# A change to a kernel

A Trainium2 kernel in raw Bass. Each change is traced through the code before it is run; then its result is given, and at the end why.

## The inputs

From the reference program:

~~~python
D_MODEL = 1024
BATCH = 1
SEQ = 512
DEPTH = 4
CHUNK = 64
N_MIXERS = 3
CONV_A_WIDTH = 31
CONV_C_WIDTH = 3
SGU_BLOCK = 128
SGU_HEADS = 8
SGU_WIDTH = 2 * D_MODEL
SGU_GROUP = SGU_WIDTH // SGU_HEADS
D_FF = -(-8 * D_MODEL // (3 * 256)) * 256
D_PLE = 256
ALPHA = (2 * DEPTH) ** 0.25
BETA = (8 * DEPTH) ** -0.25
LN_EPS = 1e-5
N_A = (DEPTH + 2) // 3
N_B = (DEPTH + 1) // 3
N_C = DEPTH // 3
kernel_name = "interleaved_conv_sgu_shortconv_deepnorm_trunk"
_drawn_inputs = setup_inputs
def setup_inputs(seed: int = 0) -> dict:
    key = jax.random.key(seed)
    ks = jax.random.split(key, 32)
    f32 = jnp.float32
    def nrm(k, shape, scale):
        return jax.random.normal(k, shape, f32) * scale
    D, E = D_MODEL, SGU_WIDTH
    return {
        "x": nrm(ks[0], (BATCH, SEQ, D), 1.0),
        "p": nrm(ks[1], (DEPTH, BATCH, SEQ, D_PLE), 1.0),
        "a_w_pw1": nrm(ks[2], (N_A, D, 2 * D), D ** -0.5),
        "a_b_pw1": nrm(ks[3], (N_A, 2 * D), 0.02),
        "a_w_dw": nrm(ks[4], (N_A, CONV_A_WIDTH, D), CONV_A_WIDTH ** -0.5),
        "a_b_dw": nrm(ks[5], (N_A, D), 0.02),
        "a_ln_g": 1.0 + nrm(ks[6], (N_A, D), 0.02),
        "a_ln_b": nrm(ks[7], (N_A, D), 0.02),
        "a_w_pw2": nrm(ks[8], (N_A, D, D), BETA * D ** -0.5),
        "b_w_in": nrm(ks[9], (N_B, D, 2 * E), D ** -0.5),
        "b_b_in": nrm(ks[10], (N_B, 2 * E), 0.02),
        "b_ln_g": 1.0 + nrm(ks[11], (N_B, E), 0.02),
        "b_ln_b": nrm(ks[12], (N_B, E), 0.02),
        "b_w_s": nrm(ks[13], (N_B, SGU_HEADS, SGU_BLOCK, SGU_BLOCK), SGU_BLOCK ** -0.5),
        "b_b_s": 1.0 + nrm(ks[14], (N_B, SGU_HEADS, SGU_BLOCK), 0.02),
        "b_w_out": nrm(ks[15], (N_B, E, D), BETA * E ** -0.5),
        "c_w_in": nrm(ks[16], (N_C, D, 3 * D), D ** -0.5),
        "c_w_conv": nrm(ks[17], (N_C, CONV_C_WIDTH, D), CONV_C_WIDTH ** -0.5),
        "c_w_out": nrm(ks[18], (N_C, D, D), BETA * D ** -0.5),
        "ln1_g": 1.0 + nrm(ks[19], (DEPTH, D), 0.02),
        "ln1_b": nrm(ks[20], (DEPTH, D), 0.02),
        "ln2_g": 1.0 + nrm(ks[21], (DEPTH, D), 0.02),
        "ln2_b": nrm(ks[22], (DEPTH, D), 0.02),
        "ffn_w_gate": nrm(ks[23], (DEPTH, D, D_FF), D ** -0.5),
        "ffn_w_up": nrm(ks[24], (DEPTH, D, D_FF), D ** -0.5),
        "ffn_w_down": nrm(ks[25], (DEPTH, D_FF, D), BETA * D_FF ** -0.5),
        "ple_w_gate": nrm(ks[26], (DEPTH, D, D), D ** -0.5),
        "ple_w_proj": nrm(ks[27], (DEPTH, D_PLE, D), D_PLE ** -0.5),
        "ple_norm_g": 1.0 + nrm(ks[28], (DEPTH, D), 0.02),
    }
def setup_inputs(seed=0):
    import zlib
    import numpy as np
    out = dict(_drawn_inputs(seed))
    spreads = {}
    factors = {'a_b_pw1': 8.0,
     'a_b_dw': 8.0,
     'a_ln_g': 54.896,
     'a_ln_b': 55.532,
     'b_b_in': 8.0,
     'b_ln_g': 64.0,
     'b_ln_b': 64.0,
     'b_b_s': 64.0,
     'ple_norm_g': 3.228,
     'ln1_g': 3.374,
     'ln1_b': 3.429,
     'ln2_g': 3.327,
     'ln2_b': 3.459}
    for name, (base, spread) in spreads.items():
        noise = np.random.default_rng([zlib.crc32(name.encode()), seed]).standard_normal(out[name].shape)
        drawn = base * np.exp(spread * noise) if base else spread * noise
        out[name] = __import__('jax').numpy.asarray(drawn.astype(out[name].dtype))
    for name, factor in factors.items():
        out[name] = (out[name] * factor).astype(out[name].dtype)
    return out
~~~

## The kernel

This version passes the check below. Parts that the changes do not touch are left out, as marked.

~~~python
from contextlib import ExitStack
import concourse.bass as bass
from concourse import mybir
ALU = mybir.AluOpType
ACT = mybir.ActivationFunctionType
F32 = mybir.dt.float32
F32R = mybir.dt.float32r
P = 128
BANK = 512
D_MODEL = 1024
SEQ = 512
DEPTH = 4
CHUNK = 64
X_PIECES = ((0, 1), (1, 1), (2, 2), (4, 2), (6, 2))
TAPS_A = 31
# ... lines 16 to 28 stand in the diff
SGU_HEADS = 8
SGU_WIDTH = 2 * D_MODEL
# ... lines 31 to 34 left out
DT = D_MODEL // P
FT = D_FF // P
# ... lines 37 to 39 left out
UK = 2
RING = 6
TILES = 4
LEAD = 4
HALF = SEQ // 2
SKEW = 4
AHEAD = RING - SKEW
class Group:
    def __init__(self, stage, index, g, unit, units, mark):
        self.stage, self.index, self.g, self.unit, self.units, self.mark = stage, index, g, unit, units, mark
        self.tail_g, self.whole = g, None
# ... lines 51 to 54 left out
    def end(self):
        return self.mark + self.units - 1 + TILES
class Stage:
    def __init__(self, kind, layer, k_tiles):
        self.kind, self.layer, self.k_tiles = kind, layer, k_tiles
        self.groups = []
        self.src0 = self.gate0 = self.prod0 = self.norm = self.apply = self.out0 = None
def plan():
    stages, freed = [], {}
    at = {"unit": 0, "g": 0, "mark": 0, "x": DT, "gate": 0, "prod": 0, "halves": 0, "apply": 0, "whole": 0}
    def stage(kind, layer, k_tiles, n_groups, source=DT, skip=None, first=0):
# ... lines 66 to 105 left out
    def write(s, tiles=DT):
        s.out0 = at["x"]
        at["x"] += tiles
    for layer in range(DEPTH):
# ... lines 110 to 149 left out
ROW_TILES = -(-N_ROWS // P)
N_ROW_DMAS = sum((ROW0[_name] + _n * DT - 1) // P - ROW0[_name] // P + 1 for _name, _n in ROW_LIST)
def trunk(nc, ins, out):
    stages, totals, freed = plan()
# ... lines 154 to 157 left out
    with ctx:
# ... lines 159 to 167 left out
        w_hi, _ = sb("w_hi", RING * UK * BANK, F32R)
        xf, _ = sb("xf", DT * SEQ)
        a_hi, a_at = sb("a_hi", DT * SEQ, F32R)
        a_lo, _ = sb("a_lo", DT * SEQ, F32R)
# ... lines 172 to 174 left out
        h_hi, h_at = sb("h_hi", FT * SEQ, F32R)
        h_lo, _ = sb("h_lo", FT * SEQ, F32R)
        h_f32 = also("h_f32", 2 * FT * SEQ, F32, h_at)
        tmp, _ = sb("tmp", 6 * SEQ)
        mean, mean_at = sb("mean", SEQ)
        var, _ = sb("var", SEQ)
# ... lines 181 to 184 left out
        prm, _ = sb("prm", ROW_TILES * P)
        ident, _ = sb("ident", P)
        ones, _ = sb("ones", P)
        ones_r, _ = sb("ones_r", P, F32R)
        small, _ = sb("small", 128)
        assert base[0] <= nc.sbuf_usable_end, (base[0], nc.sbuf_usable_end)
        psum = ctx.enter_context(nc.psum_tensor("psum", [P, 8 * BANK], F32))
        raw_u = [raw[:, r * UK * BANK:(r + 1) * UK * BANK] for r in range(RING)]
        hi_u = [w_hi[:, r * UK * BANK:(r + 1) * UK * BANK] for r in range(RING)]
        lo_u = [w_lo[:, r * UK * BANK:(r + 1) * UK * BANK] for r in range(RING)]
        def tiles(t, m, n=1, width=SEQ):
            return t[:, m * width:(m + n) * width]
        def tile3(t, m, n, width=SEQ):
            return tiles(t, m, n, width).rearrange("p (n s) -> p n s", n=n)
        def many(ap, n):
            return ap.rearrange("p (o w) -> p o w", o=1).broadcast_to([P, n, ap.shape[1]])
        def bank(g, j, n=1):
            b = (g % 2) * TILES + j
            return psum[:, b * BANK:(b + n) * BANK]
# ... lines 204 to 235 left out
        HL = FT
# ... lines 237 to 239 left out
        CONV_Y = HL + 8
        PROJ, PROJ_SQ = DT, 0
        V_BIAS, ROW_SUM, B_S, W_T, W_S = HL + 10, HL + 14, HL + 16, HL + 18, HL + 20
# ... lines 243 to 249 left out
        SPLIT_HIGH = (CONV_Y + DT) * SEQ
        N_LOW = (HL * SEQ - SPLIT_LOW) // CW
# ... lines 252 to 258 stand in the diff
                return mean_var[:, 0:CW]
            if slot < N_LOW:
                at = SPLIT_LOW + slot * CW
                return h_hi[:, at:at + CW]
            at = SPLIT_HIGH - HL * SEQ + (slot - N_LOW) * CW
            return h_lo[:, at:at + CW]
        def by_phase(ap):
            return ap.rearrange("p (v q) -> p q v", q=2)
        def phased(ap):
# ... lines 268 to 279 stand in the diff
            return t[:, at:at + TILE_ROWS]
# ... lines 281 to 288 stand in the diff
            return tiles(tmp, n % 2), tiles(tmp, 2 + n % 2)
        def prm_taps(s):
            c = ROW0["a_w_dw"] + s.layer // 3 * TAPS_A * DT
            return prm[:, c:c + TAPS_A * DT]
        taps_hi = h_lo[:, TAPS_AT:TAPS_AT + TAPS_A * DT]
        taps_lo = h_f32[:, HL * SEQ + TAPS_AT + TAPS_A * DT:HL * SEQ + TAPS_AT + 2 * TAPS_A * DT]
        def diag(k, part):
            n, per = 2 * k + part, DT * SEQ // P
# ... lines 297 to 303 stand in the diff
            if f < MIX_FIRST:
                return tiles(h_lo, ROW_SUM - HL + f)
            return tiles(h_hi, f - MIX_FIRST) if f < MIX_FIRST + DT else tiles(h_lo, f - MIX_FIRST - DT)
# ... lines 307 to 313 stand in the diff
            return tile3(a_f32, TT * half, TT)[:, :, c:c + n * P]
        def out_bank(m):
            return stages[-1].groups[0 if m < TILES + 2 else 1].g, m % TILES if m < TILES else m % 2
        def out_psum(m0, n, t0=0, n_t=TT):
            g, c = out_bank(m0)
            return bank(g, t0, n_t).rearrange("p (t d) -> p t d", t=n_t)[:, :, c * P:(c + n) * P]
        used = []
# ... lines 321 to 326 stand in the diff
            return next(s for s in stages if s.kind == "ffn_in" and s.layer == layer)
# ... lines 328 to 333 stand in the diff
        x_hi_ready = sem("x_hi_ready")
# ... lines 335 to 365 left out
        diag_ready = sem("diag_ready")
# ... lines 367 to 371 left out
        conv_sums = sem("conv_sums")
# ... lines 373 to 380 stand in the diff
        proj_freed = sem("proj_freed")
# ... lines 382 to 426 left out
            def add(self, ins_):
                ins_.then_inc(self.s, 1)
                self.n += 1
            def settle(self, back=0):
                if self.n > back:
                    self.eng.wait_ge(self.s, self.n - back)
        def w_src(stage):
            L, k = stage.layer, stage.kind
            view = lambda ap: ap.rearrange("(a p) n -> p a n", p=P)
            if k == "conv_in":
                return view(ins["a_w_pw1"][L // 3]), ((0, 256), (D_MODEL, 256))
            if k == "sgu_u":
                return view(ins["b_w_in"][0]), ((0, 512),)
            if k == "sgu_v":
                return view(ins["b_w_in"][0]), ((SGU_WIDTH, 512),)
            if k == "short_in":
                return view(ins["c_w_in"][0]), ((D_MODEL, 256), (2 * D_MODEL, 256))
            if k == "short_gate":
                return view(ins["c_w_in"][0]), ((0, 512),)
            if k == "mixer_out":
                w = (ins["a_w_pw2"][L // 3], ins["b_w_out"][0], ins["c_w_out"][0])[L % 3]
                return view(w), ((0, 512),)
            if k == "ffn_out":
                return view(ins["ffn_w_down"][L]), ((0, 512),)
            if k == "ple_proj":
                return view(ins["ple_w_proj"][L]), ((0, 512),)
# ... lines 453 to 458 stand in the diff
                if u >= RING:
                    sp.wait_ge(*slot_freed(u))
# ... lines 461 to 478 stand in the diff
                sp.dma_start(x_in.rearrange("p (t d) -> p t d", t=TT)[:, :, columns],
                             ins["x"][0].rearrange("(t p) d -> p t d", p=P)[:, :, columns]).then_inc(x_landed[c], 16)
            def turn_phases(s, n):
                made, whole = turned(n)
                sp.wait_ge(phase_out, len(PHASED) * (s.layer // 3) + n + 1)
# ... lines 484 to 491 stand in the diff
                for name, n in ROW_LIST:
                    ap = ins[name]
                    ap = ap.rearrange("a b n -> (a b n)") if len(ap.shape) == 3 else ap.rearrange("a n -> (a n)")
                    rows = ap.rearrange("(r c) -> r c", c=P)
                    r, end = ROW0[name], ROW0[name] + n * DT
                    while r < end:
                        k = min(end, (r // P + 1) * P) - r
                        sp.dma_start(h_f32[r % P:r % P + k, CONV_Y * SEQ + (r // P) * P:CONV_Y * SEQ + (r // P + 1) * P],
                                     rows[r - ROW0[name]:r - ROW0[name] + k, :]).then_inc(row_landed, 16)
# ... lines 501 to 503 left out
            for s in stages:
                for grp in s.groups:
                    for ku in range(grp.units):
# ... lines 507 to 516 left out
                        if u + 1 < len(x_landed):
                            load_x(u + 1)
# ... lines 519 to 525 stand in the diff
                            sp.wait_ge(pe_done, s.groups[0].mark)
                            sp.dma_start(tiles(h_f32, V_BIAS, 4), ins["b_b_in"][0:1, SGU_WIDTH:2 * SGU_WIDTH]
                                         .broadcast_to([P, SGU_WIDTH])).then_inc(sgu_landed, 16)
                            sp.dma_start(tiles(h_f32, B_S, 2), ins["b_b_s"].rearrange("a h t -> a (h t)")
                                         .broadcast_to([P, SGU_HEADS * SGU_BLOCK])).then_inc(sgu_landed, 16)
                            sp.dma_start(tiles(h_f32, W_S, 2).rearrange("p (h s) -> p h s", h=SGU_HEADS),
                                         ins["b_w_s"][0].rearrange("h t s -> t h s")).then_inc(sgu_landed, 16)
            for part, (m0, n) in enumerate(OUT_PARTS):
                sp.wait_ge(*((out_copied, part + 1) if part < 2 else (out_last, 2)))
# ... lines 535 to 538 left out
        def _(pool):
# ... lines 540 to 544 left out
            pool.memset(rep, 0.0).then_inc(const_ready, 1)
            pool.wait_ge(const_ready, 4)
            for r in range(2):
                pool.affine_select(out=rep, in_=rep, compare_op=ALU.not_equal, fill=1.0,
# ... lines 549 to 554 stand in the diff
            def turn_x(m):
                pe.wait_ge(x_landed[next(c for c, (m0, n) in enumerate(X_PIECES) if m0 <= m < m0 + n)], 16)
                if m >= TILES:
                    pe.wait_ge(xf_ready, m - TILES + 1)
                for t in range(TT):
                    last = pe.transpose(bank(1, m % TILES)[:, t * P:(t + 1) * P],
                                        x_in[:, t * D_MODEL + m * P:t * D_MODEL + (m + 1) * P], ident[:, :])
                last.then_inc(x_t_done, 1)
# ... lines 563 to 581 left out
            def unit_by_k(s, grp, ku, waits, last=None, between=None):
                slot, by_token = (grp.unit + ku) % RING, s.kind == "sgu_v"
                first = grp.unit == 0
# ... lines 585 to 628 left out
            def source(s, k):
# ... lines 630 to 634 left out
                if s.kind == "mixer_out" and s.layer % 3 == 1:
                    _, t, m = u_tile(k)
# ... lines 637 to 650 left out
            def phase_tap(s, n, e):
                at = e % 2 * (CW // 2) + e // 2
                for w, x in ((0, 1), (1, 0), (0, 0)):
# ... lines 654 to 660 stand in the diff
                x_hi, x_lo = (conv_split(len(PHASED), part)[:, h * HALF + k:h * HALF + k + HALF] for part in range(2))
                pe.matmul(o, diag(k, 0), x_lo, start=(k == 0), stop=False)
# ... lines 663 to 683 stand in the diff
                        if n == len(PHASED) - 1 and e == CENTRE_AT:
                            take_half(s.taps_g + 1)
                            centre(s)
                    last.then_inc(taps_done, 1)
                pe.wait_ge(conv_lo_ready, len(SPLIT_TILES) * (c + 1))
                pe.wait_ge(phase_out, len(PHASED) * c + len(PHASED) - 1)
                for h in range(2):
                    o = hcol(taps_bank(s, h), h)
                    for part, (k0, k1) in enumerate(LAST_PARTS):
                        if h == 0:
                            pe.wait_ge(diag_ready, n_diags * c + n_diag + part + 1)
                        for k in range(k0, k1):
                            last = last_tap(k, o, h)
# ... lines 697 to 705 left out
            def stats_half(s, h):
# ... lines 707 to 714 left out
                last = pe.matmul(sum_z, ones[:, :], hcol(tiles(tmp, 5), h), start=True, stop=(h == 0))
                if h == 1:
                    pe.wait_ge(z_added, s.norm + 1)
                    for j in range(2):
                        last = pe.matmul(sum_z, ones[:, :], hcol(tiles(pair_sums, j), h), start=False, stop=(j == 1))
# ... lines 720 to 730 left out
            def starts(grp, k, j, h):
                first = k == (UK * (grp.units - SKEW) if grp.whole is not None else 0)
# ... lines 733 to 862 left out
            def turn_mix(s):
                take_half(s.table_g)
                pe.wait_ge(sgu_landed, 48)
                for h in range(SGU_HEADS):
                    last = pe.transpose(bank(s.table_g, 0, 2)[:, h * P:(h + 1) * P],
                                        tiles(h_f32, W_S, 2)[:, h * P:(h + 1) * P], ident[:, :])
                last.then_inc(ws_t_done, 1)
            def mix_rows(s):
                pe.wait_ge(ws_t_ready, 1)
                for i in range(2):
                    last = pe.matmul(bank(s.table_g, 2 + i), ones[:, :], tiles(h_f32, W_T + i), start=True, stop=True)
                last.then_inc(rowsum_done, 1)
            def mix(s, q):
# ... lines 876 to 878 left out
                for f in range(TILES * q, TILES * (q + 1)):
                    head = f * P // (SGU_WIDTH // SGU_HEADS)
                    for t in range(TT):
                        last = pe.matmul(bank(g, f % TILES)[:, t * P:(t + 1) * P], v[:, t, f * P:(f + 1) * P],
# ... lines 883 to 929 left out
        def _(act):
            own = Steps(act, act_step)
            def load_first(a, landed):
                view, columns = w_src(stages[0])
                dst = raw_u[0].rearrange("p (a n) -> p a n", a=UK)
                for i, (c, _) in enumerate(columns):
                    act.dma_start(dst[:, a, 256 * i:256 * (i + 1)], view[:, a, c:c + 256]).then_inc(landed, 16)
            load_first(0, first_landed)
# ... lines 938 to 945 stand in the diff
                    split(u)
                split_end[0] = max(end, split_end[0])
            act.copy(ones_r[:, :], ones[:, :]).then_inc(prm_ready, 1)
            act.wait_ge(first_landed, 32)
            act.copy(hi_u[0][:, 0:BANK], raw_u[0][:, 0:BANK]).then_inc(first_hi, 1)
            for m in range(DT):
                if m == 1:
                    act.wait_ge(raw_landed[0], 32)
                    act.copy(hi_u[0][:, BANK:2 * BANK], raw_u[0][:, BANK:2 * BANK]).then_inc(hi_ready, 1)
# ... lines 955 to 961 left out
            act.copy(prm[:, 0:N_ROWS], psum[:, TILES * BANK:TILES * BANK + N_ROWS]).then_inc(prm_ready, 1)
# ... lines 963 to 968 left out
                own.add(act.activation(small[:, 120:121], ones[:, 0:1], ACT.Sqrt))
# ... lines 970 to 979 stand in the diff
                i = u - s.groups[2].unit
                if i == 0:
# ... lines 982 to 987 left out
            def more_blocks(s, n, k0, k1):
                for k in range(k0, k1):
                    block_tap(s, n, k)
            def last_diags(s, part):
                c, m = s.layer // 3, DT - 1
                for k in range(*LAST_PARTS[part]):
                    act.activation(diag(k, 0), ident[:, :], ACT.Copy, scale=col("a_w_dw", c * TAPS_A + k, m))
                    ins_ = act.activation(diag(k, 1), ident[:, :], ACT.Copy, scale=taps_lo[:, k * DT + m:k * DT + m + 1])
                ins_.then_inc(diag_ready, 1)
            def conv_hi(s, i):
                x = conv_x[:, SPLIT_TILES[i], :]
                if i < len(PHASED):
                    act.copy(phased(conv_split(i, 0)), by_phase(x)).then_inc(conv_hi_ready, 1)
                else:
                    act.copy(conv_split(i, 0), x).then_inc(conv_hi_ready, 1)
            def phase_evict(s, n):
                act.wait_ge(taps_done, (len(PHASED) + 2) * (s.layer // 3) + n + 1)
# ... lines 1005 to 1011 stand in the diff
            def conv_begin(s, m, k):
                c = s.layer // 3
                act.activation(tiles(h_f32, CONV_Y + m), conv_x[:, m, k:k + SEQ], ACT.Identity,
                               bias=col("a_b_dw", c, m), scale=col("a_w_dw", c * TAPS_A + k, m)).then_inc(conv_begun, 1)
            def save_centre(s):
                act.wait_ge(centre_done, s.layer // 3 + 1)
                act.activation(mean[:, :], bank(s.taps_g + 1, 0), ACT.Copy, scale=2.0).then_inc(centre_saved, 1)
# ... lines 1019 to 1117 left out
            def epilogue(s, grp):
# ... lines 1119 to 1121 left out
                if s.kind == "conv_in":
                    for i in range(2):
                        act.wait_ge(pe_done, grp.tile(2 + i))
# ... lines 1125 to 1127 left out
                    if grp.index == 0:
                        act.copy(taps_hi, prm_taps(s)).then_inc(taps_hi_ready, 1)
                    if grp.index == 3:
                        act.wait_ge(pe_done, s.groups[-1].end())
# ... lines 1132 to 1159 stand in the diff
                if s.kind == "short_in":
                    act.wait_ge(pe_done, grp.tile(1))
                    act.copy(tiles(tmp, 2 * (g % 2), 2), bank(g, 0, 2)).then_inc(gate_ready, 1)
                if s.kind == "short_gate":
                    act.wait_ge(prod_ready, s.prod0 + grp.index + 1)
                    for m in range(TILES * grp.index, TILES * (grp.index + 1)):
                        act.copy(tiles(a_hi, m), tiles(h_f32, CONV_Y + m)).then_inc(x_hi_ready, 1)
# ... lines 1167 to 1207 left out
            def mixer_out(s):
                first, last = s.groups
# ... lines 1210 to 1249 left out
            for s in stages:
# ... lines 1251 to 1259 left out
                for grp in s.groups:
                    if s.kind == "conv_in" and grp.index > 0:
                        for u in range(split_end[0], grp.unit + grp.units + LEAD):
# ... lines 1263 to 1269 stand in the diff
                    split_to(grp.unit + grp.units + LEAD)
                    epilogue(s, grp)
            act.wait_ge(out_t_done, 2)
            act.copy(out_sb(*OUT_PARTS[1]), out_psum(*OUT_PARTS[1])).then_inc(out_copied, 1)
            act.wait_ge(out_t_done, 3)
            act.copy(out_sb(*OUT_PARTS[2])[:, 0:2], out_psum(*OUT_PARTS[2], 0, 2)).then_inc(out_last, 1)
        @block.vector
        def _(dve):
# ... lines 1278 to 1282 left out
            def weight_lo(u):
                dve.wait_ge(hi_ready, u + 1)
                dve.tensor_tensor(lo_u[u % RING], raw_u[u % RING], hi_u[u % RING].bitcast(F32), ALU.subtract)\
# ... lines 1286 to 1292 stand in the diff
            def first_weight_lo(a, ready, done):
                dve.wait_ge(ready, 1)
                part = slice(a * BANK, (a + 1) * BANK)
                dve.tensor_tensor(lo_u[0][:, part], raw_u[0][:, part], hi_u[0][:, part].bitcast(F32), ALU.subtract)\
# ... lines 1297 to 1312 left out
            def three(ap, n):
                return ap.rearrange("p (n s) -> p n s", n=n)
# ... lines 1315 to 1318 left out
                dve.tensor_tensor(ysum[:, :], tiles(tmp, 4), tiles(tmp, 5), ALU.add).then_inc(ysum_ready, 1)
            def conv_evict(s, h):
# ... lines 1321 to 1340 stand in the diff
            def conv_sums_of(s):
                c = s.layer // 3
                y = lambda m, n: tiles(h_f32, CONV_Y + m, n)
                sum_z, sum_sq, both = tiles(tmp, 5), tiles(tmp, 4), tiles(tmp, 4, 2)
                dve.wait_ge(centre_saved, c + 1)
                dve.tensor_tensor(three(y(0, 4), 4), three(y(0, 4), 4), many(mean[:, :], 4), ALU.subtract).then_inc(z_ready, 1)
                own.settle()
                dve.wait_ge(phase_placed, 2 * (c + 1))
                own.add(dve.tensor_tensor(three(y(4, 2), 2), three(y(4, 2), 2), many(mean[:, :], 2), ALU.subtract))
                own.add(dve.tensor_tensor(y(7, 1), y(7, 1), mean[:, :], ALU.subtract))
                dve.wait_ge(z_ready, 6 * c + 1)
# ... lines 1352 to 1358 stand in the diff
                own.add(dve.tensor_tensor(tiles(h_f32, 0, 2), tiles(h_f32, 0, 2), tiles(h_f32, 2, 2), ALU.add))
                dve.wait_ge(z_ready, 6 * c + 4)
                own.settle(back=1)
# ... lines 1362 to 1399 left out
            def conv_lo(s, i):
                dve.wait_ge(conv_hi_ready, len(SPLIT_TILES) * (s.layer // 3) + i + 1)
                lo, x, hi = conv_split(i, 1), conv_x[:, SPLIT_TILES[i], :], conv_split(i, 0).bitcast(F32)
                if i < len(PHASED):
                    lo, x, hi = phased(lo), by_phase(x), phased(hi)
                dve.tensor_tensor(lo, x, hi, ALU.subtract).then_inc(conv_lo_ready, 1)
# ... lines 1406 to 1482 left out
                dve.scalar_tensor_tensor(hcol(var, h), hcol(half_bank(s, h, 1), h if s.kind == "conv_in" else 0), EPS, hcol(var, h),
                                         ALU.add, ALU.subtract).then_inc(half_var, 1)
# ... lines 1485 to 1618 left out
            def convolve(s, m0, w_name, w0, first, end, taps, bias, fresh=True, lo_end_at=0):
                begun = s.kind == "conv_in" and m0 > 0 and fresh
                if begun:
                    dve.wait_ge(conv_begun, 3 * (s.layer // 3) + 2)
                for k in range(first, end):
                    if k > first and (k - first) % 3 == 0:
                        lo_to(min(lo_end[0] + 1, lo_end_at))
                    for m in (m0, m0 + 1) if k > first or not begun else ():
                        x = conv_x[:, m, PAD - taps + 1 + k:PAD - taps + 1 + k + SEQ]
                        y = tiles(h_f32, CONV_Y + m)
                        w = col(w_name, w0 + k, m)
                        own.settle(back=1)
                        if k == first and fresh and bias is not None:
                            own.add(dve.tensor_scalar(y, x, w, col(bias, s.layer // 3, m), ALU.mult, ALU.add))
                        elif k == first and fresh:
                            own.add(dve.tensor_scalar(y, x, w, None, ALU.mult))
                        else:
                            own.add(dve.scalar_tensor_tensor(y, x, w, y, ALU.mult, ALU.add))
            def tap_alone(s, m, k, y, fresh=False):
                x, w = conv_x[:, m, k:k + SEQ], col("a_w_dw", s.layer // 3 * TAPS_A + k, m)
                if fresh:
# ... lines 1640 to 1652 stand in the diff
                for i in range(2):
                    m = 2 * grp.index + i
                    ins_ = dve.scalar_tensor_tensor(conv_x[:, m, PAD:PAD + SEQ], bank(grp.g, i),
                                                    col("a_b_pw1", 2 * (s.layer // 3), m), tiles(gate, i),
                                                    ALU.add, ALU.mult)
# ... lines 1658 to 1676 left out
            def epilogue(s, grp):
# ... lines 1678 to 1692 left out
                if s.kind == "conv_in":
                    y = lambda m, n: tiles(h_f32, CONV_Y + m, n)
                    w = ("a_w_dw", s.layer // 3 * TAPS_A)
                    if grp.index == 0:
# ... lines 1697 to 1700 left out
                        ahead = s.groups[3].unit + s.groups[3].units + LEAD
# ... lines 1702 to 1704 left out
                    if grp.index == 2:
                        gated_input(s, s.groups[2])
                        ahead = s.groups[3].unit + s.groups[3].units + LEAD
# ... lines 1708 to 1710 left out
                        conv_lo(s, 1)
                        lo_more()
                        convolve(s, 0, *w, 24, TAPS_A, TAPS_A, "a_b_dw", fresh=False, lo_end_at=ahead)
                        own.settle()
# ... lines 1715 to 1729 stand in the diff
                        for k in range(TAPS_PE + 1, TAPS_A):
                            own.settle()
                            tap_alone(s, DT - 1, k, tiles(h_f32, CONV_Y + DT - 1))
                        conv_sums_of(s)
                        conv_norm(s)
                if s.kind == "short_gate":
                    own.settle()
                    y4 = tiles(h_f32, CONV_Y + TILES * grp.index, 4)
                    dve.wait_ge(pe_done, grp.end())
# ... lines 1739 to 1855 left out
    arrays, ins = {}, {}
# ... lines 1857 to 1859 left out
        ins[name] = nc.dram_tensor(f"in_{name}_dram", a.shape, mybir.dt.from_np(a.dtype), kind="ExternalInput").ap()
# ... lines 1861 to 1864 left out
~~~

## The check

Each version is built for the chip and then run in the instruction-level simulator with its race detector on. The run must end, and the outputs must be finite and agree with the reference within bounds. A version can fail by a data race, a semaphore race, a deadlock, NaN or inf, wrong values, a read of memory that it has not written, or a refusal by the build. The simulator fills memory that was never written with NaN and refuses most reads of bytes that still belong to an earlier tile. The race detector takes semaphore waits and drains, with what follows from them, as order. Queue order serves between TensorE's matmuls and transposes, except in the row-tile case below; on another engine it does not order a compute instruction's write after an earlier compute instruction's read, whatever the distance. It also counts as data races, when nothing orders them, two engines on one PSUM bank and 32-partition quadrant, reads included; two matmuls from different row tiles of one tiling mode into one bank and quadrant; and two Pool instructions in which different Q7 cores both read or both write the same 16 partitions, the cores being counted from each operand's start partition. A wait on an engine's compute instruction covers its earlier compute instructions. Most reads of SBUF or PSUM bytes last written under another tensor's name are refused, padding included.

## Change 1, to the kernel above

~~~diff
--- before.py
+++ after.py
@@ -16,13 +16,11 @@
 TAPS_C = 3
 TAPS_PE = 27
 LAST_PARTS = ((0, 9), (9, 14), (14, 18), (18, 22), (22, 25), (25, TAPS_PE))
-DIAGS_TO_CENTRE = 4
-DIAGS_TO_EVICT = 5
+PARTS_TO_EVICT = 4
 TAPS_LAST = 9
 CENTRE_AT = 24
-K_SHARED = 6
-SHARED = 2
-PHASED = ((4, 0), (5, 0), (3, K_SHARED), (6, 0))
+PHASED = (4, 5, 6)
+ADD_LAG = 2
 TILE_ROWS = P // 2
 DIAGS_A_UNIT = 6
 SGU_BLOCK = 128
@@ -252,7 +250,7 @@
         N_SPLIT = 2 * len(PHASED) + 1
         TAPS_AT = SPLIT_HIGH + (N_SPLIT - N_LOW) * CW - HL * SEQ
         assert TAPS_AT + 2 * TAPS_A * DT <= HL * SEQ and 2 * TAPS_PE <= 2 * DT * SEQ // P and CW <= 2 * SEQ
-        SPLIT_TILES = [m for m, _ in PHASED] + [DT - 1]
+        SPLIT_TILES = [*PHASED, DT - 1]
         def conv_split(i, part):
             slot = 2 * i + part - 1
             if slot < 0:
@@ -268,12 +266,9 @@
             return ap.rearrange("p (q v) -> p q v", q=2)
         rep = prm[:, ROW_TILES * P - TILE_ROWS:ROW_TILES * P]
         assert N_ROWS + TILE_ROWS <= ROW_TILES * P
-        SHARED_AT = (TAPS_A + 1) * TILE_ROWS
         def block_at(n, k, part):
             if n < 2:
                 return a_blocks, ((2 * n + part) * (TAPS_A + 1) + TAPS_A - k) * TILE_ROWS
-            if n == SHARED:
-                return (h_hi, h_lo)[part], SHARED_AT + (k - K_SHARED) * TILE_ROWS
             return (h_hi, h_lo)[part], (TAPS_A - k) * TILE_ROWS
         def tap_block(n, k, part):
             t, at = block_at(n, k, part)
@@ -281,8 +276,7 @@
         def block_pair(n, e, part, r):
             t, at = block_at(n, e, part)
             return t[r * TILE_ROWS:(r + 1) * TILE_ROWS, at:at + P]
-        def phase_part(n):
-            return (PHASED[n][1] + TAPS_A) // 2
+        PHASE_PART = TAPS_A // 2
         def phase_bank(s, n, r):
             return bank(s.taps_g, 2 * (n % 2) + r)
         def turned(n):
@@ -297,7 +291,7 @@
             t = (a_hi, a_lo)[n // per]
             return t[:, n % per * P:(n % per + 1) * P]
         def taps_bank(s, h):
-            return bank(s.taps_g, 0) if h == 0 else bank(s.taps_g + 1, 1)
+            return bank(s.taps_g, 2) if h == 0 else bank(s.taps_g + 1, 1)
         MIX_FIRST = TILES
         MIX_SPLITS = (2 * TILES - 1, 3 * TILES - 1)
         def uf_hi(f):
@@ -307,7 +301,9 @@
         def following(s):
             return stages[stages.index(s) + 1]
         def lo_of_unit(u):
-            return lo_ready, u + 1
+            if u in summed:
+                return lo_landed[u % RING], 16 * n_parts(u) * landings[u]
+            return lo_ready, lo_counts[u]
         OUT_PARTS = ((0, 4), (4, 2), (6, 2))
         def out_sb(m0, n):
             half, c = m0 // TILES, m0 % TILES * P
@@ -321,6 +317,14 @@
         for s in stages:
             for grp in s.groups:
                 used += [grp.used(ku) for ku in range(grp.units)]
+        summed_runs = [[u for grp in s.groups + following(s).groups for u in range(grp.unit, grp.unit + grp.units) if u >= RING]
+                       for s in stages if s.kind == "conv_in"]
+        summed = set().union(*summed_runs)
+        landings, lo_counts = [], []
+        for u in range(totals["unit"]):
+            before = [v for v in range(u % RING, u + 1, RING) if (v in summed) == (u in summed)]
+            landings.append(len(before))
+            lo_counts.append((lo_counts[-1] if u else 0) + (u not in summed))
         def slot_freed(u):
             return pe_done, used[u - RING]
         def ffn_in(layer):
@@ -328,6 +332,8 @@
         def sem(name):
             return ctx.enter_context(nc.semaphore(name))
         raw_landed = [sem(f"raw_landed{r}") for r in range(RING)]
+        hi_landed = [sem(f"hi_landed{r}") for r in range(RING)]
+        lo_landed = [sem(f"lo_landed{r}") for r in range(RING)]
         hi_ready = sem("hi_ready")
         lo_ready = sem("lo_ready")
         pe_done = sem("pe_done")
@@ -373,8 +379,6 @@
         enter_done = sem("enter_done")
         taps_done = sem("taps_done")
         phase_out = sem("phase_out")
-        no_blocks = sem("no_blocks")
-        shared_blocks = sem("shared_blocks")
         phase_turned = [sem(f"phase_turned{n}") for n in range(len(PHASED))]
         phase_placed = sem("phase_placed")
         proj_sq = sem("proj_sq")
@@ -453,6 +457,24 @@
             if k == "ple_gate":
                 return view(ins["ple_w_gate"][L]), ((0, 512),)
             assert False, k
+        def parts_of(s, grp, k0):
+            rows, whole = slice(k0, k0 + UK), slice(None)
+            if s.kind == "ffn_in":
+                both = [ins[name][s.layer].rearrange("(a p) n -> p a n", p=P) for name in ("ffn_w_gate", "ffn_w_up")]
+                return [((whole, whole, slice(256 * i, 256 * (i + 1))),
+                         view[:, rows, 256 * grp.index:256 * (grp.index + 1)]) for i, view in enumerate(both)]
+            view, columns = w_src(s)
+            starts = [c + step * grp.index for c, step in columns]
+            if len(starts) == 2:
+                return [((whole, whole, slice(256 * i, 256 * (i + 1))), view[:, rows, c:c + 256])
+                        for i, c in enumerate(starts)]
+            if grp.unit + k0 // UK in summed:
+                return [((whole, whole), view[:, rows, starts[0]:starts[0] + BANK])]
+            return [((whole, i), view[:, k0 + i, starts[0]:starts[0] + BANK]) for i in range(UK)]
+        def unit_place(u):
+            return next((s, grp, u - grp.unit) for s in stages for grp in s.groups if grp.unit <= u < grp.unit + grp.units)
+        def n_parts(u):
+            return len(w_src(unit_place(u)[0])[1])
         @block.sync
         def _(sp):
             def load(u, parts):
@@ -461,18 +483,6 @@
                 dst = raw_u[u % RING].rearrange("p (a n) -> p a n", a=UK)
                 for to, view in parts:
                     sp.dma_start(dst[to], view).then_inc(raw_landed[u % RING], 16)
-            def parts_of(s, grp, k0):
-                rows, whole = slice(k0, k0 + UK), slice(None)
-                if s.kind == "ffn_in":
-                    both = [ins[name][s.layer].rearrange("(a p) n -> p a n", p=P) for name in ("ffn_w_gate", "ffn_w_up")]
-                    return [((whole, whole, slice(256 * i, 256 * (i + 1))),
-                             view[:, rows, 256 * grp.index:256 * (grp.index + 1)]) for i, view in enumerate(both)]
-                view, columns = w_src(s)
-                starts = [c + step * grp.index for c, step in columns]
-                if len(starts) == 2:
-                    return [((whole, whole, slice(256 * i, 256 * (i + 1))), view[:, rows, c:c + 256])
-                            for i, c in enumerate(starts)]
-                return [((whole, i), view[:, k0 + i, starts[0]:starts[0] + BANK]) for i in range(UK)]
             def load_x(c):
                 m, n = X_PIECES[c]
                 columns = slice(m * P, (m + n) * P)
@@ -484,8 +494,7 @@
                 for q in range(2):
                     for r in range(2):
                         sp.dma_start(whole[r * TILE_ROWS:(r + 1) * TILE_ROWS, q * HALF:(q + 1) * HALF],
-                                     made[(q ^ (n == SHARED)) * TILE_ROWS:((q ^ (n == SHARED)) + 1) * TILE_ROWS,
-                                          r * HALF:(r + 1) * HALF])\
+                                     made[q * TILE_ROWS:(q + 1) * TILE_ROWS, r * HALF:(r + 1) * HALF])\
                           .then_inc(phase_turned[n], 16)
             def load_rows():
                 n_dma = 0
@@ -519,7 +528,8 @@
                         if s.kind == "mixer_out" and s.layer % 3 == 0 and grp.index == 1 and ku == AHEAD:
                             for n in range(len(PHASED)):
                                 turn_phases(s, n)
-                        load(u, parts_of(s, grp, ku * UK))
+                        if u not in summed:
+                            load(u, parts_of(s, grp, ku * UK))
                         if grp.unit + ku == RING - 1:
                             load_rows()
                         if s.kind == "ple_gate" and s.layer == 0 and grp.index == 1 and ku == 1:
@@ -549,6 +559,24 @@
                                    base=-r * TILE_ROWS, pattern=[[-1, TILE_ROWS]], channel_multiplier=1)\
                     .then_inc(const_ready, 1)
                 pool.wait_ge(const_ready, 5 + r)
+            def load_hi(u):
+                s, grp, ku = unit_place(u)
+                pool.wait_ge(*slot_freed(u))
+                dst = hi_u[u % RING].rearrange("p (a n) -> p a n", a=UK)
+                for to, view in parts_of(s, grp, ku * UK):
+                    pool.dma_start(dst[to], view).then_inc(hi_landed[u % RING], 16)
+            def add_raw(u):
+                s, grp, ku = unit_place(u)
+                pool.wait_ge(hi_ready, u + 1)
+                dst = lo_u[u % RING].rearrange("p (a n) -> p a n", a=UK)
+                for to, view in parts_of(s, grp, ku * UK):
+                    pool.dma_start(dst[to], view, accum_op=ALU.add).then_inc(lo_landed[u % RING], 16)
+            for run in summed_runs:
+                for i in range(len(run) + ADD_LAG):
+                    if i < len(run):
+                        load_hi(run[i])
+                    if i >= ADD_LAG:
+                        add_raw(run[i - ADD_LAG])
         @block.tensor
         def _(pe):
             pe.wait_ge(const_ready, 3)
@@ -654,7 +682,7 @@
                     for r in range(2):
                         moving = conv_split(n, x)[r * TILE_ROWS:(r + 1) * TILE_ROWS, at:at + HALF]
                         last = pe.matmul(phase_bank(s, n, r)[:, 0:HALF], block_pair(n, e, w, r), moving,
-                                         start=(e == PHASED[n][1] and (w, x) == (0, 1)),
+                                         start=(e == 0 and (w, x) == (0, 1)),
                                          stop=(e == TAPS_A and (w, x) == (0, 0)))
                 return last
             def last_tap(k, o, h):
@@ -663,21 +691,17 @@
                 pe.matmul(o, diag(k, 1), x_hi, start=False, stop=False)
                 return pe.matmul(o, diag(k, 0), x_hi, start=False, stop=(k == TAPS_PE - 1))
             def conv_taps(s):
-                c, n_diags, n_diag = s.layer // 3, 2 * (len(PHASED) - 1) + len(LAST_PARTS), 0
+                c, n_diags, n_diag = s.layer // 3, 2 * len(PHASED) + len(LAST_PARTS), 0
                 pe.wait_ge(pe_done, s.groups[-1].end())
                 take_half(s.taps_g)
-                for n, (m, k0) in enumerate(PHASED):
+                for n in range(len(PHASED)):
                     pe.wait_ge(conv_lo_ready, len(SPLIT_TILES) * c + n + 1)
                     if n >= 2:
                         pe.wait_ge(phase_out, len(PHASED) * c + n - 1)
-                    if n == SHARED:
-                        pe.wait_ge(no_blocks, c + 1)
-                        pe.wait_ge(shared_blocks, 2 * (c + 1))
-                    else:
-                        n_diag += 1
-                        pe.wait_ge(diag_ready, n_diags * c + n_diag)
-                    for e in range(k0, TAPS_A + 1):
-                        if n != SHARED and e == phase_part(n):
+                    n_diag += 1
+                    pe.wait_ge(diag_ready, n_diags * c + n_diag)
+                    for e in range(TAPS_A + 1):
+                        if e == PHASE_PART:
                             n_diag += 1
                             pe.wait_ge(diag_ready, n_diags * c + n_diag)
                         last = phase_tap(s, n, e)
@@ -938,8 +962,13 @@
             load_first(1, raw_landed[0])
             act.wait_ge(const_ready, 3)
             def split(u):
-                act.wait_ge(raw_landed[u % RING], 32 * (u // RING + 1))
-                act.copy(hi_u[u % RING], raw_u[u % RING]).then_inc(hi_ready, 1)
+                r = u % RING
+                if u in summed:
+                    act.wait_ge(hi_landed[r], 16 * n_parts(u) * landings[u])
+                    act.activation(lo_u[r], hi_u[r].bitcast(F32), ACT.Copy, scale=-1.0).then_inc(hi_ready, 1)
+                    return
+                act.wait_ge(raw_landed[r], 32 * landings[u])
+                act.copy(hi_u[r], raw_u[r]).then_inc(hi_ready, 1)
             split_end = [0]
             def split_to(end):
                 for u in range(split_end[0], min(end, totals["unit"])):
@@ -970,10 +999,10 @@
             def no_block(t, at):
                 return act.activation(t[:, at:at + TILE_ROWS], rep, ACT.Copy, scale=0.0)
             def block_tap(s, n, k):
-                c, (m, k0) = s.layer // 3, PHASED[n]
+                c, m = s.layer // 3, PHASED[n]
                 act.activation(tap_block(n, k, 0), rep, ACT.Copy, scale=col("a_w_dw", c * TAPS_A + k, m))
                 ins_ = act.activation(tap_block(n, k, 1), rep, ACT.Copy, scale=taps_lo[:, k * DT + m:k * DT + m + 1])
-                if k + 1 in (phase_part(n), TAPS_A):
+                if k + 1 in (PHASE_PART, TAPS_A):
                     ins_.then_inc(diag_ready, 1)
             def split_with_diags(s, u):
                 split_to(u + 1)
@@ -1005,7 +1034,7 @@
                 both = bank(s.taps_g, 2 * (n % 2), 2).rearrange("p (r v) -> p r v", r=2)[:, :, 0:HALF]
                 act.copy(turned(n)[0].rearrange("p (r v) -> p r v", r=2), both).then_inc(phase_out, 1)
             def phase_place(s, n):
-                m = PHASED[n][0]
+                m = PHASED[n]
                 act.wait_ge(phase_turned[n], 64 * (s.layer // 3 + 1))
                 act.activation(by_phase(tiles(h_f32, CONV_Y + m)), phased(turned(n)[1]), ACT.Identity,
                                bias=col("a_b_dw", s.layer // 3, m)).then_inc(phase_placed, 1)
@@ -1132,28 +1161,24 @@
                         for t in (h_hi, h_lo):
                             for z in range(2):
                                 no_block(t, z * (TAPS_A + 1) * TILE_ROWS)
-                            last = no_block(t, SHARED_AT + (TAPS_A - K_SHARED + 1) * TILE_ROWS)
-                        last.then_inc(no_blocks, 1)
-                        more_blocks(s, 3, 0, phase_part(3))
+                        more_blocks(s, 2, 0, PHASE_PART)
                         act.wait_ge(prod_ready, s.prod0 + 4)
+                        conv_hi(s, 2)
                         conv_hi(s, 3)
-                        conv_hi(s, 4)
                         conv_begin(s, DT - 1, TAPS_PE)
                         split_more(AHEAD)
                         phase_evict(s, 0)
-                        more_blocks(s, 3, phase_part(3), TAPS_A)
-                        phase_evict(s, 1)
+                        more_blocks(s, 2, PHASE_PART, TAPS_A)
                         phase_place(s, 0)
                         last_diags(s, 0)
+                        phase_evict(s, 1)
+                        last_diags(s, 1)
                         phase_place(s, 1)
+                        save_centre(s)
+                        for part in range(2, PARTS_TO_EVICT):
+                            last_diags(s, part)
                         phase_evict(s, 2)
-                        for part in range(1, DIAGS_TO_CENTRE):
-                            last_diags(s, part)
-                        save_centre(s)
-                        for part in range(DIAGS_TO_CENTRE, DIAGS_TO_EVICT):
-                            last_diags(s, part)
-                        phase_evict(s, 3)
-                        for part in range(DIAGS_TO_EVICT, len(LAST_PARTS)):
+                        for part in range(PARTS_TO_EVICT, len(LAST_PARTS)):
                             last_diags(s, part)
                         conv_squares(s)
                         conv_norm(s)
@@ -1263,7 +1288,7 @@
                             split_with_diags(s, u)
                             if u == s.groups[3].unit + s.groups[3].units + 1:
                                 act.wait_ge(prod_ready, s.prod0 + 3)
-                                for i in range(3):
+                                for i in range(2):
                                     conv_hi(s, i)
                                 conv_begin(s, 2, 0)
                                 conv_begin(s, 3, 0)
@@ -1286,7 +1311,8 @@
                    .then_inc(lo_ready, 1)
             def lo_to(end):
                 for u in range(lo_end[0], min(end, totals["unit"])):
-                    weight_lo(u)
+                    if u not in summed:
+                        weight_lo(u)
                 lo_end[0] = max(end, lo_end[0])
             def lo_more(n=1):
                 lo_to(lo_end[0] + n)
@@ -1321,20 +1347,8 @@
                 z, o = tiles(h_f32, CONV_Y + DT - 1), taps_bank(s, h)
                 dve.wait_ge(taps_done, (len(PHASED) + 2) * (s.layer // 3) + len(PHASED) + 1 + h)
                 dve.tensor_tensor(hcol(z, h), hcol(o, h), hcol(z, h), ALU.add).then_inc(z_ready, 1)
-            def phase_add(s, n):
-                dve.wait_ge(phase_turned[n], 64 * (s.layer // 3 + 1))
-                own.settle()
-                y = by_phase(tiles(h_f32, CONV_Y + PHASED[n][0]))
-                own.add(dve.tensor_tensor(y, y, phased(turned(n)[1]), ALU.add))
-            def make_shared_blocks(s, part):
-                dve.wait_ge(pe_done, s.groups[-1].end())
-                m, n = PHASED[SHARED][0], TAPS_A - K_SHARED
-                taps = (taps_lo if part else prm_taps(s)).rearrange("p (k m) -> p k m", m=DT)[:, K_SHARED:TAPS_A, m:m + 1]
-                to = (h_hi, h_lo)[part][:, SHARED_AT + TILE_ROWS:SHARED_AT + (n + 1) * TILE_ROWS]
-                dve.tensor_tensor(three(to, n), many(rep, n), taps.broadcast_to([P, n, TILE_ROWS]), ALU.mult)\
-                   .then_inc(shared_blocks, 1)
             def place_centred(s, n):
-                m = PHASED[n][0]
+                m = PHASED[n]
                 dve.wait_ge(phase_turned[n], 64 * (s.layer // 3 + 1))
                 dve.scalar_tensor_tensor(by_phase(tiles(h_f32, CONV_Y + m)), phased(turned(n)[1]), col("a_b_dw", s.layer // 3, m),
                                          by_phase(mean[:, :]), ALU.add, ALU.subtract).then_inc(z_ready, 3)
@@ -1352,7 +1366,7 @@
                 own.add(dve.tensor_tensor(both, y(0, 2), y(2, 2), ALU.add))
                 own.settle()
                 own.add(dve.tensor_tensor(both, both, y(4, 2), ALU.add))
-                place_centred(s, 3)
+                place_centred(s, 2)
                 own.settle()
                 own.add(dve.tensor_tensor(sum_z, sum_sq, sum_z, ALU.add))
                 dve.wait_ge(sq_ready, 4 * c + 1)
@@ -1640,13 +1654,6 @@
                     own.add(dve.tensor_scalar(y, x, w, None, ALU.mult))
                 else:
                     own.add(dve.scalar_tensor_tensor(y, x, w, y, ALU.mult, ALU.add))
-            def convolve_alone(s, m, first, end):
-                sums = tiles(h_f32, CONV_Y + m), tiles(tmp, 5)
-                for k in range(first, end):
-                    own.settle(back=1)
-                    tap_alone(s, m, k, sums[(k - first) % 2], fresh=(k == first + 1))
-                own.settle()
-                own.add(dve.tensor_tensor(sums[0], sums[0], sums[1], ALU.add))
             def gated_input(s, grp):
                 gate = tiles(tmp, 2 * (grp.g % 2), 2)
                 dve.wait_ge(gate_ready, s.gate0 + grp.index + 1)
@@ -1715,15 +1722,10 @@
                         convolve(s, 2, *w, 0, 4, TAPS_A, "a_b_dw", lo_end_at=ahead)
                         gated_input(s, s.groups[3])
                         conv_lo(s, 2)
-                        for part in range(2):
-                            make_shared_blocks(s, part)
-                        convolve(s, 2, *w, 4, K_SHARED, TAPS_A, "a_b_dw", fresh=False, lo_end_at=ahead)
                         conv_lo(s, 3)
-                        conv_lo(s, 4)
+                        convolve(s, 2, *w, 4, TAPS_A, TAPS_A, "a_b_dw", fresh=False, lo_end_at=ahead)
                         lo_to(ahead)
                         lo_more(AHEAD)
-                        convolve_alone(s, 2, K_SHARED, TAPS_A)
-                        phase_add(s, 2)
                         norm_centre_sum(y)
                     if grp.index == 3:
                         dve.wait_ge(conv_begun, 3 * (s.layer // 3 + 1))
~~~

### Trace

1. The diff in order:
- Constants: `SHARED`, `K_SHARED`, `DIAGS_TO_CENTRE` and `DIAGS_TO_EVICT` go. `PHASED = (4, 5, 6)`, `PARTS_TO_EVICT = 4` and `ADD_LAG = 2` arrive. `SPLIT_TILES` becomes 4, 5, 6, 7.
- `block_at`, `PHASE_PART = 15`: block columns in `a_blocks`, `h_hi`, `h_lo`. `taps_bank` for h = 0 moves to bank 2 of the tap group.
- `summed`, `landings`, `lo_counts`, `lo_of_unit`: wait targets for weight units. New semaphores `hi_landed[6]` and `lo_landed[6]`.
- `no_blocks` and `shared_blocks` go. `parts_of` moves and gains a one-DMA form. `n_parts` is new.
- SP: skips the raw load of summed units, and the turn loses its swap.
- Pool: `load_hi` into `hi_u`, accumulating `add_raw` into `lo_u`.
- PE: `phase_tap` and `conv_taps` counts.
- ACT: `split` for summed units, and a new order of evictions and diagonals.
- DVE: `lo_to` skips summed units; shared blocks, `phase_add` and `convolve_alone` go.

2. Phase count. `SPLIT_TILES` has 4 entries and ACT calls `conv_hi` for i = 0, 1, then 2, 3. DVE gives `conv_lo` for 1, 2, 3 in print, with i = 0 left out. `N_SPLIT = 2 * 3 + 1 = 7` slots cover i = 3, part 1 at slot 6. These counts agree.

3. `diag_ready`. PE expects `n_diags = 2*3 + 6 = 12`. `block_tap` increments at k + 1 = 15 and 31 for each of three tiles, making 6, and `last_diags` gives 6. PE steps n_diag at the start of each n and at e = 15, which is also 6. The e = 31 pair uses the zero block before tap 30, and tap 30 precedes the second increment. The numbers match.

4. Tap banks. Is bank 2 free for h = 0 of tile 7? Phase n uses banks `2*(n%2)+r`: n = 0 gives 0, 1; n = 1 gives 2, 3; n = 2 gives 0, 1. Before the last taps PE has `pe.wait_ge(phase_out, len(PHASED) * c + len(PHASED) - 1)`, which is 2 for c = 0. That is the eviction of n = 1, so banks 2 and 3 have been read, while n = 2 may still be held in banks 0 and 1. The move to bank 2 follows from that wait and closes the question.

5. ACT order against PE. `phase_evict(2)` comes after parts 0 to 3 of the diagonals; PE needs `phase_out` 2 and then diag parts 0 to 5. `save_centre` waits on a centre product that PE issues inside n = 2 at e = 24. PE needs `phase_out` 1 for n = 2, already given by `phase_evict(0)`. The second block half of n = 2 comes from `more_blocks(s, 2, PHASE_PART, TAPS_A)`, before any wait on that product. `phase_place(0)` needs `phase_turned[0]`, which SP gives after `phase_out`. No cycle appears here.

6. `place_centred(s, 2)` writes tile 6 and adds 3 to `z_ready`: 1 + 3 = 4, then two evictions give 6, in line with `6 * c`. `phase_placed` needs 2(c + 1), and ACT places 0 and 1. Good.

7. Operands of the new DMAs. `pool.dma_start(dst[to], view)` goes from float32 to a float32r tile. The Trainium skill on DMA engines counts a float32r destination as a cast and restricts casts and accumulation to GpSimd. Pool issues both, so the engine is legal. `lo_u` is first made `-hi` by ACT, then raw is added. The declaration of `w_lo` is left out. Arithmetically raw - hi is intended.

8. Ordering intended for a summed unit: Pool waits for `slot_freed(u)`, writes `hi_u`; ACT waits for `hi_landed`, writes `lo_u`; Pool waits for `hi_ready` u + 1 and adds; PE waits for `lo_landed`. The chain is sound only if the targets are exact.

9. Numbers for the targets. Layer 0 `conv_in` has 8 k-tiles, 4 units a group and four groups: units 0 to 15. The printed SP code places `turn_phases` in `mixer_out` of the same layer, and `following(s)` is that stage as far as the prints show. With 8 k-tiles and two groups it has units 16 to 23. Its `w_src` gives `((0, 512),)`, so `n_parts` is 1. `conv_in` gives two columns, so `n_parts` is 2.

10. Do both kinds share one cumulative semaphore? `hi_landed[u % RING]` is never cleared in print. Slot 4 holds unit 10 (`conv_in`), then 16 and 22 (`mixer_out`). Unit 10: two DMAs, total 32; target 16 * 2 * 1 = 32, exact. Unit 16: one DMA by the new `in summed` branch, true total 48; `landings` is 2, so target 16 * 1 * 2 = 32. That value was reached by unit 10 alone. Slot 0: units 6 and 12 give 64, and unit 18's target is 16 * 3 = 48, also already passed.

11. Consequence at unit 16. ACT executes `act.wait_ge(hi_landed[4], 32)`, already satisfied, then reads `hi_u[4]` and writes `lo_u[4]`. Pool's DMA of unit 16 writes `hi_u[4]` after its own `pe_done` wait. ACT never waits for that DMA's completion, and the skill page on DMA says only the full increment shows that the data has landed. Can another wait order them? `hi_ready` is incremented by ACT itself, and Pool's `add_raw(16)` waits on ACT, so both point the wrong way. The ACT read and the DMA write are unordered.

12. PE has the same gap: `lo_landed[4]` target 32 for unit 16 is met by unit 10's adds, so the matmul on `lo_u[4]` is unordered with the accumulating DMA.

13. Later effect. In slot 0 the first run ends at 32 + 32 + 16 = 80 with three landings. The layer 3 `conv_in` unit in that slot asks for 16 * 2 * 4 = 128 while only 112 can have arrived. ACT would stop there at the latest, and for good, since the next load in the slot needs PE to finish that unit. This lies far after unit 16.

14. Weighing. The wait undercount at the first `mixer_out` unit is certain on every schedule and is met in layer 0. The hang of step 13 is also certain, but only in layer 3. Wrong values would come behind both. The forecast is an unordered pair on `hi_u[4]`/`lo_u[4]`, with a hang as the next candidate.

Verdict before the run: it fails with a data race (chance of passing: 4 in 100).

### Result

The version failed with a data race.

~~~text
RaceCondition: Single-core race (core 0)
READ(w_hi_51) without proper synchronization with prior op WRITE(w_hi_51) that updates hi_landed4 to 48, but this READ only waited on hi_landed4 >= 32. The prior op is SDMA packets on SWDGE queue 0 (qPoolDynamic) engines 0,1,2,3,4,5,6,7,8,9,10,11,12,13,14,15 (#36 on engine 0).
Prior Instruction I-1384 :  PL DMACopy wait:S[pe_done]>=17 out=[dt.float32r@w_hi_51_set+4096:[[6144, 128], [512, 2], [1, 512]]] in=[dt.float32@in_a_w_pw2_dram_set:[[1024, 128], [131072, 2], [1, 512]]] queue=qPoolDynamic mode=Copy oob_is_err=True cce_op=AluOpType.bypass single_packet=False ant_dge_precooked=False  update:S[hi_landed4]+=16
Current Instruction I-17118 : ACT Activation wait:S[hi_landed4]>=32 out=[dt.float32r@w_lo_50_set+4096:[[6144, 128], [1, 1024]]] in=[dt.float32@w_hi_51_set+4096:[[6144, 128], [1, 1024]], 0, -1, 0] func=ActivationFunctionType.Copy  update:S[hi_ready]++1
~~~

## Trying a fix

Step 10 found it: unit 16's `load_hi` raises `hi_landed4` to 48, while ACT waits for 32. Targets must sum `n_parts` over every summed unit so far in the slot; `lo_landed` needs the same (steps 12 and 13), so one helper serves both waits.

~~~diff
--- before.py
+++ after.py
@@ -303,5 +303,5 @@
         def lo_of_unit(u):
             if u in summed:
-                return lo_landed[u % RING], 16 * n_parts(u) * landings[u]
+                return lo_landed[u % RING], sum_landed(u)
             return lo_ready, lo_counts[u]
         OUT_PARTS = ((0, 4), (4, 2), (6, 2))
@@ -476,4 +476,6 @@
         def n_parts(u):
             return len(w_src(unit_place(u)[0])[1])
+        def sum_landed(u):
+            return 16 * sum(n_parts(v) for v in range(u % RING, u + 1, RING) if v in summed)
         @block.sync
         def _(sp):
@@ -965,5 +967,5 @@
                 r = u % RING
                 if u in summed:
-                    act.wait_ge(hi_landed[r], 16 * n_parts(u) * landings[u])
+                    act.wait_ge(hi_landed[r], sum_landed(u))
                     act.activation(lo_u[r], hi_u[r].bitcast(F32), ACT.Copy, scale=-1.0).then_inc(hi_ready, 1)
                     return
~~~

Slot 4 now asks 32, 48, 64 for units 10, 16, 22, and slot 0 asks 32, 64, 80, then 112 in layer 3, each equal to what Pool has issued. Raw targets keep two DMAs a unit. No semaphore or space is added. The remaining risk is a fault past unit 16 that the first one hid, perhaps around bank 2 of the tap group in left-out lines; a pass is more likely. Chance of passing: 73 in 100.

The patched version deadlocked.

~~~text
DeadlockException: Deadlock detected!
simulate(): machine quiescent with 58 timeline(s) still parked — deadlock:
  core 0 I-126: parked on SemWait { wait: SyncWait { sync_type: semaphore, id: 120, ant_name: Some("pe_done"), wait_mode: sem_ge_imm, wait_value: Some(31), wait_reg: None }, receive_overhead_ns: 0 }
  core 0 I-1410: parked on SemWait { wait: SyncWait { sync_type: semaphore, id: 120, ant_name: Some("pe_done"), wait_mode: sem_ge_imm, wait_value: Some(29), wait_reg: None }, receive_overhead_ns: 8 }
  core 0 I-17385: parked on SemWait { wait: SyncWait { sync_type: semaphore, id: 135, ant_name: Some("y_centred"), wait_mode: sem_ge_imm, wait_value: Some(1), wait_reg: None }, receive_overhead_ns: 8 }
  core 0 I-17387: parked on DeviceAcquire { device: Engine { engine: Activation, component: WAIT_STAGE }, role: OTHER, parts: DeviceParts { mask: 65535, mode: 0 } }
[cut]
~~~

### A second try, on top of the first

The first fault is gone: no race is reported, and a deadlock it hid now shows. The message is cut; PE's timeline is not shown. By step 9's numbering `pe_done` 29 frees unit 16's slot, so I-1410 is likely Pool in `load_hi(22)`. With `ADD_LAG = 2`, `add_raw(20)` and `add_raw(21)` stand behind that wait. ACT has `split_more(AHEAD)` and DVE `lo_more(AHEAD)` two units past 20, so PE likely uses units 20 and 21 before it frees 16. PE then waits for `lo_landed`, Pool for PE. `y_centred` would follow from it. A repair must issue each add before a later slot wait. A lag of 1 still leaves unit 21 behind; 0 adds no cycle, since ACT splits units in order anyway.

~~~diff
--- before.py
+++ after.py
@@ -21,5 +21,5 @@
 CENTRE_AT = 24
 PHASED = (4, 5, 6)
-ADD_LAG = 2
+ADD_LAG = 0
 TILE_ROWS = P // 2
 DIAGS_A_UNIT = 6
~~~

Pool now issues `load_hi(u)` and `add_raw(u)` together, so units 20 and 21 are complete before the wait on `pe_done` 29. The new wait, `hi_ready` u + 1 before `load_hi(u + 1)`, needs only ACT's earlier split, which comes first in any case. No count or space changes. The use of units 20 and 21 before 16 is freed rests on left-out lines, and later layers have not yet run, so another hidden fault remains possible. Chance of passing: 77 in 100.

The patched version passed the check.

The run confirms that lag 0 ends the deadlock; neither the owner of I-1410 nor PE's use of units 20 and 21 is shown, and both were guesses at left-out lines. The patched version was not run on a chip. The second try says that units 20 and 21 are complete before the wait on `pe_done` 29. Lag 0 only issues their adds before that wait, and their landing is still told by `lo_landed`. Nor must a repair put each add before a later slot wait: only the adds that must land before that slot is freed have to come first. Both faults are cured, with more order than the cycle needs: `load_hi` no longer runs up to two units ahead of the adds, at `conv_in` units too.

## Why change 1 failed

For the race, the rule comes from the message and from the Trainium skill on DMA: only the full increment shows that the data has landed. Before the change a unit of either stage brought 32 to its slot's semaphore, so `32 * (u // RING + 1)` was exact. A chip would be harmed too, because ACT could negate the slot's old or half-landed weights.

The low targets also hid the second fault. In slot 2, units 8 and 14 bring `lo_landed` to 64, while change 1 asked only 16 * 1 * 3 = 48 for unit 20; slot 3 and unit 21 are alike. With exact targets that wait really needs `add_raw(20)`.

The second rule: a queue must not hold work that frees a slot behind a wait for that slot. Before the change DVE made these low parts through `lo_more(AHEAD)`, with no Pool load in front. That PE needs both units before it frees unit 16 is likely, as those lines are left out.

The trace in hindsight. Step 10 decided the first fault, and step 11 rightly found that `hi_ready`, which ACT itself raises, gives no order the right way. Step 12's gap on `lo_landed` follows from the same sums; no run shows it by itself, since the race on `w_hi` ended the first run.

What the trace missed is Pool's own order. Step 5 looked for a cycle between ACT and PE, and step 8 followed a single unit; neither set `load_hi` of a later unit against an add still behind it.

Step 13's hang was never reached. Its sums hold: 80 + 32 = 112 against 128, and the patched version asks 112. Step 14 named that hang as the next candidate, but the hang that came next, once the targets were exact, was another one.

To carry over. When DMAs of different part counts share one cumulative semaphore per slot, sum the real increments of each earlier user of the slot and of the present one. Check the first unit after the part count changes. Then, for a queue that both loads and finishes units, check that nothing needed to free a slot stands behind the wait for that slot.
